# A change to a kernel

A Trainium2 kernel in raw Bass. Each change is traced through the code before it is run; then its result is given, and at the end why.

## The inputs

From the reference program:

~~~python
D_MODEL = 1024
BATCH = 1
SEQ = 512
DEPTH = 2
DEC_BATCH = 1
DEC_SEQ = 32
PAST_LEN = 512
CHUNK = 64
Q_BLOCK = 128
N_EVEN = (DEPTH + 1) // 2
N_ODD = DEPTH // 2
A_WIDTH = D_MODEL // 2
A_QK_DIM = 64
A_V_DIM = 2 * A_QK_DIM
A_HEADS = A_WIDTH // A_V_DIM
B_WIDTH = D_MODEL // 2
B_DK = 128
B_HEADS = B_WIDTH // B_DK
B_DV = B_WIDTH // B_HEADS
C_WIDTH = D_MODEL
C_DK = 128
C_DV = 128
C_HEADS = C_WIDTH // C_DK
CONV_W = 4
D_FF = 2816
EVEN_PROJ = 3 * A_WIDTH + 4 * B_WIDTH
ODD_PROJ = 4 * C_WIDTH + 2 * C_HEADS
NORM_EPS = 1e-6
DIFF_NORM_EPS = 1e-5
kernel_name = 'hybrid_streaming_encoder_step'
~~~

The reference program's inputs, by name, type and shape:

~~~text
x_prompt: float32 [1, 512, 1024]
x_sample: float32 [1, 32, 1024]
cache_attn_k: float32 [1, 1, 512, 4, 2, 64]
cache_attn_v: float32 [1, 1, 512, 4, 128]
state_hgrn: float32 [1, 1, 4, 128, 128]
state_delta: float32 [1, 1, 8, 128, 128]
cache_conv: float32 [1, 1, 3, 3072]
ffn1_norm: float32 [2, 1024]
ffn1_w_in: float32 [2, 1024, 5632]
ffn1_w_out: float32 [2, 2816, 1024]
mix_norm: float32 [2, 1024]
ffn2_norm: float32 [2, 1024]
ffn2_w_in: float32 [2, 1024, 5632]
ffn2_w_out: float32 [2, 2816, 1024]
even_w_in: float32 [1, 1024, 3584]
diff_lambda: float32 [1, 4, 64]
diff_norm: float32 [1, 128]
hgrn_lb_logits: float32 [2, 512]
hgrn_norm: float32 [1, 128]
even_w_out: float32 [1, 1024, 1024]
odd_w_in: float32 [1, 1024, 4112]
conv_w: float32 [1, 4, 3072]
delta_A_log: float32 [1, 8]
delta_dt_bias: float32 [1, 8]
delta_norm: float32 [1, 128]
odd_w_out: float32 [1, 1024, 1024]
final_norm: float32 [1024]
~~~

## The kernel

This version passes the check below. Parts that the changes do not touch are left out, as marked.

~~~python
import math
from contextlib import ExitStack
import numpy as np
import concourse.bass as bass
from concourse import mybir
F32 = mybir.dt.float32
F32R = mybir.dt.float32r
I32 = mybir.dt.int32
ACT = mybir.ActivationFunctionType
ALU = mybir.AluOpType
AX_X = mybir.AxisListType.X
ds = bass.ds
P = 128
D = 1024
KT = D // P
SEQ = 512
DEC = 32
T = SEQ + DEC
# ... lines 19 to 23 left out
FJ = FF // UW
PLAIN_PARTS = ((0, 8),)
OUT_PARTS = ((0, 8), (8, 16), (16, 22))
HEADS = 4
BLK = 128
NB = SEQ // BLK
LEVELS = 7
DEC_LEVELS = 5
# ... lines 32 to 38 left out
    def __init__(self, ctx, nc, name, credit=0):
        self.sem = ctx.enter_context(nc.semaphore(name))
        self.credit = credit
    def at(self, count):
        value = count + self.credit
        return max(value, 0) if isinstance(value, int) else value
# ... lines 45 to 51 left out
        half = 1 << l
        out[:, l, :] = (s // (2 * half) == t // (2 * half)) & ((s // half) % 2 == 0) & ((t // half) % 2 == 1)
    return out
def constants():
# ... lines 56 to 67 left out
    hmask = np.zeros((P, LEVELS, HEADS, 64), np.int32)
    for l in range(LEVELS):
        right = (np.arange(P) >> l) % 2 == 1
# ... lines 71 to 81 left out
class Overlay:
    def __init__(self, nc, start, end):
        self.nc, self.at, self.end = nc, start, end
    def buf(self, name, shape, dt=F32):
        size = 4 * int(np.prod(shape[1:]))
        where = self.at
        self.at += (size + 31) // 32 * 32
        assert self.at <= self.end, f"{name}: {self.at - self.end} bytes too many"
        return self.nc.alloc_sbuf_tensor_at(name, shape, dt, offset=where)
def program(nc, io, stop_after=None):
    with ExitStack() as ctx:
        build(nc, ctx, io)
def build(nc, ctx, io):
    def sb(name, shape, dt=F32):
        return ctx.enter_context(nc.sbuf_tensor(name, shape, dt))
    passed = {eng.engine: ctx.enter_context(nc.semaphore(f"passed_{name}"))
              for name, eng in (("act", nc.scalar), ("pool", nc.gpsimd), ("dve", nc.vector), ("pe", nc.tensor))}
    def set_apart(eng):
        eng.sem_inc(passed[eng.engine], 1)
    def sig(name, credit=0):
        return Sig(ctx, nc, name, credit)
# ... lines 103 to 109 left out
    ident = sb("ident", [P, P])
    ones = sb("ones", [P, P])
    COLS = 7 * KT + 7 * 24 + 8 + 3
    cols = sb("cols", [P, COLS])
    eps = sb("eps", [P, 2])
    adt = sb("adt", [P, 16])
    lamv = sb("lamv", [P, 8])
    ps = ctx.enter_context(nc.psum_tensor("ps", [P, 8, 512], F32))
# ... lines 118 to 120 left out
    LB = 7 * KT + 7 * 24
    G3 = LB + 8
    def halves(slot):
        return ps[:, 2 * slot:2 * slot + 2, 0:TH]
    def two(ap):
# ... lines 126 to 147 left out
    mixer = Overlay(nc, arena.at, top)
    mixh = mixer.buf("mixh", [P, KT, T], F32R)
    mixl = mixer.buf("mixl", [P, KT, T], F32R)
# ... lines 151 to 168 left out
    hb = hv.buf("hb", [P, 16, T])
    hstate = [hv.buf(f"hstate{s}", [P, HEADS, P]) for s in range(2)]
    hlb = hv.buf("hlb", [P, 12])
    asel = hv.buf("asel", [P, 4, 4])
    kbuf_at = Overlay(nc, arena.at + 4 * T * 4, mixer.at)
    kbuf = kbuf_at.buf("kbuf", [P, HEADS, T])
    hmask_at = Overlay(nc, arena.at + (KT + 4) * T * 4, mixer.at)
# ... lines 176 to 188 stand in the diff
    wab = dv.buf("wab", [P, KT, 16])
    wabg = dv.buf("wabg", [P, KT, 16])
# ... lines 191 to 236 left out
    hi_done = sig("hi_done", 2)
    lo_done = sig("lo_done", 2)
    unit_done = sig("unit_done", 2)
# ... lines 240 to 256 left out
    gate_psum = sig("gate_psum")
    up_psum = sig("up_psum")
    gate_scaled = sig("gate_scaled", 2)
    gate_silu = sig("gate_silu")
    gate_rstd = sig("gate_rstd")
    h_made = sig("h_made", 2)
# ... lines 263 to 266 left out
    proj_out = sig("proj_out", 4)
    gn_sq = sig("gn_sq")
    gn_psum = sig("gn_psum")
    gn_rms = sig("gn_rms")
    gn_step = sig("gn_step")
    gn_hi = sig("gn_hi")
    mix_ready = sig("mix_ready")
# ... lines 274 to 296 left out
    an_hi = sig("an_hi")
    att_mixed = sig("att_mixed")
# ... lines 299 to 316 stand in the diff
    ab_psum = sig("ab_psum")
    ab_row = sig("ab_row")
# ... lines 319 to 323 left out
    tap0 = sig("tap0", 2)
# ... lines 325 to 359 left out
    dl_oc = sig("dl_oc")
    dl_up = sig("dl_up")
    dl_s = sig("dl_s")
# ... lines 363 to 371 left out
    FFN_UNITS = 2 * FJ + 12
    U_FFN = [0, FFN_UNITS + 18, 2 * FFN_UNITS + 18, 3 * FFN_UNITS + 38]
    U_EVEN = FFN_UNITS
    U_ODD = 3 * FFN_UNITS + 18
    VECS = 17
    def split_hi(act, u, slot, kt=KT):
# ... lines 378 to 382 left out
    def split_lo(dve, u, slot, kt=KT):
# ... lines 384 to 386 left out
    def next_kt(parts, i):
        k0, k1 = parts[(i + 1) % len(parts)]
        return k1 - k0
    def mm3(pe_out, slot, k, c, rh, rl, rk, first, last):
        w_hi = wh[slot][:, k, c * P:(c + 1) * P]
        w_lo = wl[slot][:, k, c * P:(c + 1) * P]
        for a, (w, r) in enumerate(((w_hi, rh), (w_hi, rl), (w_lo, rh))):
            for b in range(2):
                ins = nc.tensor.matmul(ps[:, 2 * pe_out + b, 0:TH], w, r[:, rk, b * TH:(b + 1) * TH],
                                       start=first and a == 0, stop=last and a == 2)
        return ins
# ... lines 398 to 437 left out
    def ffn_in_pe(pe, f, n):
        u0 = U_FFN[f]
# ... lines 440 to 464 left out
    def ffn_in_act(act, f, n):
        u0, g0 = U_FFN[f], 2 * FJ * f
# ... lines 467 to 490 left out
    def ffn_in_dve(dve, f, n):
        u0, g0 = U_FFN[f], 2 * FJ * f
        def pair(j):
# ... lines 494 to 504 left out
            for c in range(2):
# ... lines 506 to 508 left out
                else:
                    dve.wait_ge(unit_done.sem, unit_done.at(u0 + 2 * j + 2))
                nc.vector.tensor_tensor(two(sq[c][:]), halves(2 + c), two(gbuf[c][:]), ALU.mult).then_inc(h_made.sem, 1)
            for c in range(2):
                dve.wait_ge(hh_ready.sem, hh_ready.at(g0 + 2 * j + c + 1))
                nc.vector.tensor_tensor(tile(hl, 2 * j + c), sq[c][:], tile(hh, 2 * j + c).bitcast(F32),
                                        ALU.subtract).then_inc(hl_ready.sem, 1)
# ... lines 516 to 522 stand in the diff
                    step = q * len(parts) + i
# ... lines 524 to 533 stand in the diff
                        if c == 0 and i == len(parts) - 1:
                            last.then_inc(res_psum.sem, 1)
                    last.then_inc(unit_done.sem, 1)
    def out_act(act, u0, parts, n, end):
        final = end
        def pair(jj, q, end):
# ... lines 540 to 589 left out
    def stream_ffn(sp, f, w_in, w_out):
        u0 = U_FFN[f]
# ... lines 592 to 602 left out
    def stream_plain(sp, u0, w, n_pairs, col=lambda j: 2 * UW * j):
# ... lines 604 to 636 left out
    def head_norm_act(act, g, src, work, src_ready, col, dst0, eps_i):
        src_ready(act)
        nc.scalar.activation(work, src, ACT.Square).then_inc(gn_sq.sem, 1)
        act.wait_ge(gn_psum.sem, gn_psum.at(g + 1))
        nc.scalar.activation(work.rearrange("p h (a b) -> p (h a) b", a=2), ps[:, :, 0:TH], ACT.Sqrt,
                             scale=1.0 / P, bias=eps[:, eps_i:eps_i + 1]).then_inc(gn_rms.sem, 1)
        act.wait_ge(gn_step.sem, gn_step.at(head_norm_steps(g)))
        nc.scalar.activation(mixh[:, dst0:dst0 + 4, :], work, ACT.Copy, scale=col).then_inc(gn_hi.sem, 1)
    def head_norm_steps(g):
        return 3 + 3 * g
    def head_norm_pe(pe, g, work, banks_free):
        pe.wait_ge(gn_sq.sem, gn_sq.at(g + 1))
        banks_free(pe)
        for h in range(HEADS):
            for b in range(2):
                ins = nc.tensor.matmul(ps[:, 2 * h + b, 0:TH], ones[:], work[:, h, b * TH:(b + 1) * TH],
                                       start=True, stop=True)
        ins.then_inc(gn_psum.sem, 1)
    def head_norm_dve(dve, g, src, work, col, dst0, gate=None):
        done = head_norm_steps(g)
        dve.wait_ge(gn_rms.sem, gn_rms.at(g + 1))
        first = done - (2 if gate is None else 3)
        nc.vector.reciprocal(work, work).then_inc(gn_step.sem, 1)
        dve.wait_ge(gn_step.sem, gn_step.at(first + 1))
        nc.vector.tensor_tensor(work, src, work, ALU.mult).then_inc(gn_step.sem, 1)
        if gate is not None:
            dve.wait_ge(gn_step.sem, gn_step.at(first + 2))
            nc.vector.tensor_tensor(work, work, gate, ALU.mult).then_inc(gn_step.sem, 1)
        dve.wait_ge(gn_hi.sem, gn_hi.at(g + 1))
        nc.vector.scalar_tensor_tensor(out=mixl[:, dst0:dst0 + 4, :], in0=work, scalar=col,
                                       in1=mixh[:, dst0:dst0 + 4, :].bitcast(F32), op0=ALU.mult,
                                       op1=ALU.subtract).then_inc(mix_ready.sem, 1)
# ... lines 669 to 977 left out
    def even_proj_act(act, n):
# ... lines 979 to 1005 left out
        act.wait_ge(proj_out.sem, proj_out.at(28))
        nc.scalar.activation(hb[:, 14:16, :], hb[:, 14:16, :], ACT.Silu).then_inc(hg_gate.sem, 1)
    def even_proj_dve(dve, n):
        def evac(tp):
            even_tile_done(dve, tp)
            nc.vector.tensor_tensor(two(even_dst(tp)), halves(tp % 2), two(rstd[:]), ALU.mult).then_inc(proj_out.sem, 1)
        def norm_mul(h):
            dve.wait_ge(an_wide.sem, an_wide.at(h + 1))
            nc.vector.tensor_tensor(two(att[:, 8 + h, :]), halves(3 - h % 2), two(att[:, h, :]), ALU.mult).then_inc(an_mul.sem, 1)
        def norm_lo(h):
# ... lines 1016 to 1022 stand in the diff
        dve.wait_ge(hg_prep.sem, hg_prep.at(1))
        nc.vector.memset(asel[:].rearrange("p a b -> p (a b)")[:, 0:16:5], 1.0).then_inc(hg_prep.sem, 1)
        for j in range(FIRST):
            split_lo(dve, U_EVEN + j + 1, (j + 1) % 2)
# ... lines 1027 to 1057 left out
        dve.wait_ge(hg_gate.sem, hg_gate.at(2))
        nc.vector.tensor_scalar(hlb[:, 8:12], hlb[:, 4:8], -1.0, 1.0, ALU.mult, ALU.add).then_inc(hg_prep.sem, 1)
        dve.wait_ge(hg_prep.sem, hg_prep.at(3))
        for h in range(HEADS):
            nc.vector.tensor_scalar(hb[:, 4 + h, :], hb[:, 4 + h, :], hlb[:, 8 + h:9 + h], hlb[:, 4 + h:5 + h],
                                    ALU.mult, ALU.add).then_inc(hg_prep.sem, 1)
        evac(2 * j)
        for h in range(HEADS):
            dve.wait_ge(hg_prep.sem, hg_prep.at(4 + h))
            nc.vector.tensor_scalar(kbuf[:, h, :], hb[:, 4 + h, :], -1.0, 1.0, ALU.mult, ALU.add).then_inc(hg_prep.sem, 1)
# ... lines 1068 to 1260 stand in the diff
    L2_ORDER = [8, 9, 10, 11, 0, 1, 2, 3, 12, 13, 14, 15, 4, 5, 6, 7]
    def odd_banks(i):
# ... lines 1263 to 1265 left out
    def odd_proj_pe(pe, n):
        def before_tile(i):
            if 3 <= i:
                last = i - 3 if i <= 24 else {25: 22}.get(i, i - 2)
                pe.wait_ge(proj_out.sem, proj_out.at(I_ODD + last + 1))
# ... lines 1271 to 1514 left out
        def __init__(self, b):
            self.b, self.dec = b, b == NB
            self.n = DEC if self.dec else BLK
            self.levels = DEC_LEVELS if self.dec else LEVELS
            self.state = sdec if self.dec else sprompt
# ... lines 1520 to 1523 left out
        def lev(self, l, g):
            return 2 * LEVELS * self.b + 2 * l + g + 1
        def lez(self, l, g):
            return 2 * (LEVELS - 1) * self.b + 2 * (l - 1) + g + 1
        def tokens(self, kind, g):
            c0 = 8 * kind + HEADS * g
            return db[:, c0:c0 + HEADS, self.b * BLK:self.b * BLK + self.n]
# ... lines 1531 to 1535 left out
    def bank(g, i, n, rows=P):
        return ps[0:rows, 4 * g + i, 0:HEADS * n].rearrange("p (h t) -> p h t", h=HEADS)
# ... lines 1538 to 1704 left out
    def odd_act(act, n):
# ... lines 1706 to 1715 left out
        act.wait_ge(dl_s.sem, dl_s.at(2 * NB))
        for g in GROUPS:
            act.dma_start(io["delta_prompt"][0, 0].rearrange("h d e -> d h e")[:, 4 * g:4 * g + 4, :], sprompt[g][:]).then_inc(dl_stored.sem, 16)
        delta_act(act, DBlock(NB))
        act.wait_ge(dl_s.sem, dl_s.at(2 * GB))
        for g in GROUPS:
            act.dma_start(io["delta_sample"][0, 0].rearrange("h d e -> d h e")[:, 4 * g:4 * g + 4, :], sdec[g][:]).then_inc(dl_stored.sem, 16)
        for g in range(2):
            head_norm_act(act, 1 + g, db[:, 4 * g:4 * g + 4, :], db[:, 8 + 4 * g:12 + 4 * g, :], lambda e: e.wait_ge(dl_oc.sem, dl_oc.at(2 * GB)),
                          cols[:, G3 + 2:G3 + 3], 4 * g, 0)
        act.wait_ge(dl_stored.sem, dl_stored.at(64))
    def odd_dve(dve, n):
        conv_dve(dve, n)
        dve.wait_ge(dl_tables.sem, dl_tables.at(32))
# ... lines 1730 to 1733 left out
        dve.wait_ge(dl_state_in.sem, dl_state_in.at(32))
        delta_dve(dve, DBlock(NB))
        dve.wait_ge(gate_done.sem, gate_done.at(8))
        for g in range(2):
            head_norm_dve(dve, 1 + g, db[:, 4 * g:4 * g + 4, :], db[:, 8 + 4 * g:12 + 4 * g, :], cols[:, G3 + 2:G3 + 3], 4 * g,
                          dgate[:, 4 * g:4 * g + 4, :])
    def odd_pool(pool):
        pool.wait_ge(l2_done.sem, l2_done.at(16))
        pool.wait_ge(dl_tables.sem, dl_tables.at(32))
        for b in range(GB):
            delta_pool(pool, DBlock(b))
    def odd_pe(pe, n):
        odd_proj_pe(pe, n)
        pe.wait_ge(proj_out.sem, proj_out.at(I_ODD + 32))
# ... lines 1748 to 1750 left out
            delta_pe(pe, DBlock(b))
        pe.wait_ge(dl_state_in.sem, dl_state_in.at(32))
        delta_pe(pe, DBlock(NB))
        for g in range(2):
            head_norm_pe(pe, 1 + g, db[:, 8 + 4 * g:12 + 4 * g, :],
                         lambda e: (e.wait_ge(dl_s.sem, dl_s.at(2 * GB)), e.wait_ge(gn_rms.sem, gn_rms.at(1 + g))))
        pe.wait_ge(gn_rms.sem, gn_rms.at(3))
    def load_pe(pe):
        pe.wait_ge(vec_loaded.sem, vec_loaded.at(16 * VECS))
        pe.wait_ge(consts_set.sem, consts_set.at(1))
        for m in range(KT):
            nc.tensor.transpose(ps[:, 6, 7 * m:7 * m + 7], rows_gain[:, m * P:(m + 1) * P], ident[0:7, 0:7])
        for m in range(24):
            nc.tensor.transpose(ps[:, 6, 7 * (KT + m):7 * (KT + m) + 7], rows_conv[:, m * P:(m + 1) * P], ident[0:7, 0:7])
        for m in range(4):
            nc.tensor.transpose(ps[:, 6, LB + 2 * m:LB + 2 * m + 2], rows_lb[:, m * P:(m + 1) * P], ident[0:2, 0:2])
        nc.tensor.transpose(ps[:, 6, G3:G3 + 3], rows_g3[:], ident[0:3, 0:3]).then_inc(cols_psum.sem, 1)
# ... lines 1768 to 1807 left out
    def output_pe(pe, n):
        def rows(b, r):
            for m in range(KT):
                ins = nc.tensor.transpose(ps[0:r, 2 * (b % 3) + m // 4, (m % 4) * P:(m % 4 + 1) * P],
                                          yt[:, m, b * P:b * P + r], ident[:])
            ins.then_inc(y_psum.sem, 1)
# ... lines 1814 to 1833 left out
    def output_act(act, n):
        act.wait_ge(ssq_psum.sem, ssq_psum.at(n + 1))
        nc.scalar.activation(ycol[:, 0:NB], ps[:, 6, 0:NB], ACT.Sqrt, scale=1.0 / D, bias=eps[:, 0:1])
        nc.scalar.activation(ycol[0:DEC, NB:NB + 1], ps[0:DEC, 6, NB:NB + 1], ACT.Sqrt, scale=1.0 / D,
                             bias=eps[0:DEC, 0:1]).then_inc(rms_ready.sem, 1)
        act.wait_ge(rstd_ready.sem, rstd_ready.at(n + 1))
        for i, (b, r) in enumerate(YB[0::2]):
            act.wait_ge(y_psum.sem, y_psum.at(b + 1))
            nc.scalar.activation(yout[b][0:r, :].rearrange("p (a n) -> p a n", a=2), y_banks(b, r), ACT.Copy,
                                 scale=ycol[0:r, b:b + 1]).then_inc(y_act.sem, 1)
# ... lines 1844 to 1855 left out
    def _(sp):
# ... lines 1857 to 1865 left out
        stream_plain(sp, U_ODD, io["odd_w_in"][0], 8)
        stream_plain(sp, U_ODD + 16, io["odd_w_out"][0], 2)
        stream_ffn(sp, 3, io["ffn2_w_in"][1], io["ffn2_w_out"][1])
# ... lines 1869 to 1875 stand in the diff
            for r, name in enumerate(("ffn1_norm", "mix_norm", "ffn2_norm")):
# ... lines 1877 to 1907 left out
    def _(pool):
# ... lines 1909 to 1920 left out
        ffn_in_pool(pool, 3, 5)
# ... lines 1922 to 1928 stand in the diff
        nc.vector.memset(ones[:], 1.0).then_inc(consts_set.sem, 1)
# ... lines 1930 to 1940 left out
        out_dve(dve, U_ODD + 16, 4, PLAIN_PARTS, 5, 1.0, False)
        ffn_in_dve(dve, 3, 5)
        out_dve(dve, U_FFN[3] + 2 * FJ, 5, OUT_PARTS, 6, 0.5, True)
# ... lines 1944 to 1957 stand in the diff
        out_pe(pe, U_FFN[2] + 2 * FJ, 3, OUT_PARTS, hh, hl, 4, hidden_ready(2))
        odd_pe(pe, 4)
        out_pe(pe, U_ODD + 16, 4, PLAIN_PARTS, mixh, mixl, 5, lambda e, k: e.wait_ge(mix_ready.sem, mix_ready.at(3)))
        ffn_in_pe(pe, 3, 5)
        out_pe(pe, U_FFN[3] + 2 * FJ, 5, OUT_PARTS, hh, hl, 6, hidden_ready(3))
        output_pe(pe, 6)
OUTPUTS = (
    ("y_prompt", (1, SEQ, D)), ("y_sample", (1, DEC, D)),
    ("k_prompt", (1, 1, SEQ, HEADS, 2, 64)), ("v_prompt", (1, 1, SEQ, HEADS, P)),
    ("hgrn_prompt", (1, 1, HEADS, P, P)), ("delta_prompt", (1, 1, 2 * HEADS, P, P)), ("conv_prompt", (1, 1, CONV - 1, 3 * D)),
# ... lines 1968 to 1970 left out
def kernel(**inputs):
# ... lines 1972 to 1975 left out
    io = {name: nc.dram_tensor(name, a.shape, mybir.dt.from_np(a.dtype), kind="ExternalInput").ap()
          for name, a in arrays.items()}
    io.update({name: nc.dram_tensor(name, shape, F32, kind="ExternalOutput").ap() for name, shape in OUTPUTS})
# ... lines 1979 to 1981 left out
~~~

## The check

Each version is built for the chip and then run in the instruction-level simulator with its race detector on. The run must end, and the outputs must be finite and agree with the reference within bounds. A version can fail by a data race, a semaphore race, a deadlock, NaN or inf, wrong values, a read of memory that it has not written, or a refusal by the build. The simulator fills memory that was never written with NaN and refuses most reads of bytes that still belong to an earlier tile.

## Change 1, to the kernel above

~~~diff
--- before.py
+++ after.py
@@ -176,13 +176,17 @@
     hmask = hmask_at.buf("hmask", [P, LEVELS * HEADS * 64], I32)
     an_row = sq[0][0:4, :]
     hw = Overlay(nc, norm_at.at, norm_end)
-    hk = [hw.buf(f"hk{s}", [P, HEADS, BLK]) for s in range(2)]
-    hq = [hw.buf(f"hq{s}", [P, HEADS, BLK]) for s in range(2)]
-    hvb = [hw.buf(f"hvb{s}", [P, HEADS, BLK]) for s in range(2)]
-    htot = [hw.buf(f"htot{s}", [P, 2 * HEADS * BLK]) for s in range(2)]
-    hs = [hw.buf(f"hs{s}", [P, HEADS, BLK]) for s in range(2)]
-    hkn = [hw.buf(f"hkn{s}", [P, HEADS, P]) for s in range(2)]
-    hvn = [hw.buf(f"hvn{s}", [P, HEADS, P]) for s in range(2)]
+    hw2 = Overlay(nc, mixer.at, mixer.at + 12 * T * 4)
+    chain_at = [hw, hw, hw, hw2, hw2]
+    hq = [chain_at[a].buf(f"hq{a}", [P, HEADS, DEC if a == NB else BLK]) for a in range(NB + 1)]
+    htot = [chain_at[a].buf(f"htot{a}", [P, HEADS * (DEC if a == NB else BLK)]) for a in range(NB + 1)]
+    hs = [chain_at[a].buf(f"hs{a}", [P, HEADS, BLK]) for a in range(NB + 1)]
+    hkn = [chain_at[a].buf(f"hkn{a}", [P, HEADS, P]) for a in range(NB + 1)]
+    hvn = [chain_at[a].buf(f"hvn{a}", [P, HEADS, P]) for a in range(NB + 1)]
+    hon = hw2.buf("hon", [P, HEADS, P])
+    hst = [hw.buf(f"hst{s}", [P, HEADS, P]) for s in range(2)] + [hw2.buf("hst2", [P, HEADS, P]), hstate[0]]
+    hsum = hw2.buf("hsum", [P, NB + 1, HEADS])
+    hroot = hw2.buf("hroot", [P, NB + 1, HEADS])
     dv = Overlay(nc, mixer.at, top)
     db = dv.buf("db", [P, 24, T])
     dtail = dv.buf("dtail", [P, 24, 6])
@@ -299,18 +303,32 @@
     hg_tables = sig("hg_tables")
     hg_gate = sig("hg_gate")
     hg_prep = sig("hg_prep")
-    hg_staged = sig("hg_staged")
-    hg_q = sig("hg_q", 1)
+    hg_q0 = sig("hg_q0")
+    hg_dg = sig("hg_dg")
+    hg_s0 = sig("hg_s0")
+    hg_lv = sig("hg_lv")
+    hg_q = sig("hg_q")
+    hg_s = sig("hg_s")
     hg_tot = sig("hg_tot")
     hg_k = sig("hg_k")
-    hg_psum = sig("hg_psum")
-    hg_s = sig("hg_s", 2)
-    hg_t = sig("hg_t")
-    hg_tn = sig("hg_tn")
+    hg_vt = sig("hg_vt")
+    hg_vn = sig("hg_vn")
+    hg_kt = sig("hg_kt")
+    hg_kn = sig("hg_kn")
+    hg_up = sig("hg_up")
+    hg_half = sig("hg_half")
+    hg_state = sig("hg_state")
     hg_o = sig("hg_o")
-    hg_oc = sig("hg_oc", 1)
-    hg_up = sig("hg_up", 1)
-    hg_state = sig("hg_state", 1)
+    hg_oc = sig("hg_oc")
+    hg_osq = sig("hg_osq")
+    hg_sum = sig("hg_sum")
+    hg_root = sig("hg_root")
+    hg_rec = sig("hg_rec")
+    hg_on = sig("hg_on")
+    hg_turn = sig("hg_turn")
+    hg_og = sig("hg_og")
+    hg_hi = sig("hg_hi")
+    hg_lo = sig("hg_lo")
     hg_stored = sig("hg_stored")
     ab_loaded = sig("ab_loaded")
     ab_gain = sig("ab_gain")
@@ -516,7 +534,7 @@
         pair(0)
         with dve.Fori(1, FJ) as j:
             pair(j)
-    def out_pe(pe, u0, o, parts, rh, rl, n, src_ready):
+    def out_pe(pe, u0, o, parts, rh, rl, n, src_ready, between=None):
         for jj in range(2):
             for q in range(2):
                 for i, (k0, k1) in enumerate(parts):
@@ -524,10 +542,20 @@
                     u = u0 + 2 * len(parts) * jj + step
                     slot = step % 2
                     pe.wait_ge(lo_done.sem, lo_done.at(u + 1))
+                    early = KT // 2 if between and jj == 0 and q == 0 else k0
+                    for c in range(2):
+                        if early == k0:
+                            break
+                        between(pe, c, False)
+                        for k in range(k0, early):
+                            if c == 0:
+                                src_ready(pe, k)
+                            mm3(2 * q + c, slot, k, c, rh, rl, k, k == 0, False)
+                        between(pe, c, True)
                     for c in range(2):
                         if i == 0:
                             pe.wait_ge(x_ready.sem, x_ready.at(8 * n + 4 * jj + 2 * q + c - 3))
-                        for k in range(k0, k1):
+                        for k in range(early, k1):
                             if jj == 0 and q == 0 and c == 0:
                                 src_ready(pe, k)
                             last = mm3(2 * q + c, slot, k - k0, c, rh, rl, k, k == 0, k == parts[-1][1] - 1)
@@ -1016,7 +1044,6 @@
             dve.wait_ge(an_hi.sem, an_hi.at(h + 1))
             nc.vector.scalar_tensor_tensor(out=mixl[:, h, :], in0=att[:, 8 + h, :], scalar=lamv[:, 6:7],
                                            in1=mixh[:, h, :].bitcast(F32), op0=ALU.mult, op1=ALU.subtract).then_inc(att_mixed.sem, 1)
-        nc.vector.memset(hstate[0][:], 0.0)
         nc.vector.memset(asel[:], 0.0).then_inc(hg_prep.sem, 1)
         lbr = cols[:, LB:LB + 8].rearrange("p (m r) -> p m r", r=2)
         nc.vector.tensor_tensor(hlb[:, 0:4], lbr[:, :, 0], lbr[:, :, 1], ALU.subtract)
@@ -1068,193 +1095,262 @@
         evac(2 * j + 1)
     def width(b):
         return P * (b + 1)
-    H_EV = 2 * (LEVELS + 1)
-    def spans(buf, n, half):
-        v = buf[:] if n == BLK else buf[:, :, 0:n]
-        return v.rearrange("p h (x two f) -> p h x two f", two=2, f=half)
-    def tot_off(l):
-        return HEADS * BLK * 2 - (HEADS * BLK * 2 >> l)
-    def level_total(a, n, l):
-        return htot[a][:, tot_off(l):tot_off(l) + HEADS * n // (1 << l)]
-    class HBlock:
-        def __init__(self, i):
-            self.dec = i is None
-            self.blocks = (0,) if self.dec else (0, 1)
-            self.n = DEC if self.dec else BLK
-            self.levels = DEC_LEVELS if self.dec else LEVELS
-            self.ev0 = 2 * H_EV if self.dec else H_EV * i
-            self.lv0 = 4 * LEVELS if self.dec else 2 * LEVELS * i
-            self.blk0 = NB if self.dec else 2 * i
-            self.state = hstate[1] if self.dec else hstate[0]
-        def ev(self, lev, a):
-            return self.ev0 + len(self.blocks) * lev + a + 1
-        def lv(self, l, a):
-            return self.lv0 + len(self.blocks) * l + a + 1
-        def tokens(self, buf, c0, a):
-            if self.dec:
-                return buf[:, c0:c0 + HEADS, SEQ:T]
-            return buf[:, c0:c0 + HEADS, ds((self.blk0 + a) * BLK, BLK)]
-    def hgrn_stage_act(act, hg):
-        for a in hg.blocks:
-            act.wait_ge(hg_q.sem, hg_q.at(hg.ev(-1, a) if hg.dec else hg.ev0))
-            set_apart(act)
-            act.wait_ge(hg_up.sem, hg_up.at(hg.blk0))
-            set_apart(act)
-            nc.scalar.activation(hk[a][:, :, 0:hg.n], hg.tokens(kbuf, 0, a), ACT.Copy)
-            nc.scalar.activation(level_total(a, hg.n, 0).rearrange("p (h t) -> p h t", h=HEADS), hg.tokens(hb, 4, a), ACT.Copy)
-            nc.scalar.activation(hvb[a][:, :, 0:hg.n], hg.tokens(hb, 8, a), ACT.Copy).then_inc(hg_staged.sem, 1)
-    def hgrn_block_act(act, hg):
-        hgrn_stage_act(act, hg)
-        n = hg.n
-        for a in hg.blocks:
-            act.wait_ge(hg_t.sem, hg_t.at(hg.blk0 + a + 1))
-            set_apart(act)
-            nc.scalar.activation(hkn[a][0:n], ps[0:n, 4 + a, :].rearrange("p (h d) -> p h d", h=HEADS), ACT.Copy)
-            nc.scalar.activation(hvn[a][0:n], ps[0:n, 6 + a, :].rearrange("p (h d) -> p h d", h=HEADS), ACT.Copy).then_inc(hg_tn.sem, 1)
-        for a in hg.blocks:
-            act.wait_ge(hg_o.sem, hg_o.at(hg.blk0 + a + 1))
-            set_apart(act)
-            nc.scalar.activation(hg.tokens(hb, 0, a), ps[:, 4 + a, 0:HEADS * n].rearrange("p (h t) -> p h t", h=HEADS),
-                                 ACT.Copy).then_inc(hg_oc.sem, 1)
-    def hgrn_block_pool(pool, hg):
-        for l in range(hg.levels):
-            half = 1 << l
-            for a in hg.blocks:
-                if l == 0:
-                    pool.wait_ge(hg_staged.sem, hg_staged.at(hg.blk0 + a + 1))
-                    set_apart(pool)
-                else:
-                    pool.wait_ge(hg_k.sem, hg_k.at(hg.lv(l - 1, a)))
-                    set_apart(pool)
-                nblk = HEADS * hg.n // (2 * half)
-                t = level_total(a, hg.n, l).rearrange("p (x two) -> p x two", two=2)
-                nc.gpsimd.tensor_tensor(level_total(a, hg.n, l + 1), t[:, :, 0], t[:, :, 1], ALU.mult).then_inc(hg_tot.sem, 1)
-                pool.wait_ge(hg_psum.sem, hg_psum.at(hg.ev(l + 1, a)))
-                set_apart(pool)
-                left = spans(hk[a], hg.n, half)[:, :, :, 0, :]
-                right_tot = t.rearrange("p (h x) two -> p h x two", h=HEADS)[:, :, :, 1:2].broadcast_to([P, HEADS, nblk // HEADS, half])
-                nc.gpsimd.tensor_tensor(left, left, right_tot, ALU.mult).then_inc(hg_k.sem, 1)
-    def hgrn_block_dve(dve, hg):
-        n = hg.n
-        for a in hg.blocks:
-            dve.wait_ge(hg_staged.sem, hg_staged.at(hg.blk0 + a + 1))
-            nc.vector.tensor_tensor(hq[a][:, :, 0:n], hg.tokens(hb, 0, a), hg.tokens(hb, 4, a), ALU.mult).then_inc(hg_q.sem, 1)
-        for a in hg.blocks:
-            dve.wait_ge(hg_psum.sem, hg_psum.at(hg.ev(0, a)))
-            nc.vector.tensor_tensor(hs[a][0:n, :, 0:n], ps[0:n, 2 * a, 0:HEADS * n].rearrange("p (h t) -> p h t", h=HEADS),
-                                    ident[0:n, 0:n].unsqueeze(1).broadcast_to([n, HEADS, n]), ALU.mult).then_inc(hg_s.sem, 1)
-        for l in range(hg.levels):
-            half = 1 << l
-            for a in hg.blocks:
-                dve.wait_ge(hg_psum.sem, hg_psum.at(hg.ev(l + 1, a)))
-                if l:
-                    dve.wait_ge(hg_tot.sem, hg_tot.at(hg.lv(l - 1, a)))
-                dve.wait_ge(hg_q.sem, hg_q.at(hg.ev(l, a)))
-                t = level_total(a, n, l).rearrange("p (h x two) -> p h x two", h=HEADS, two=2)
-                nblk = n // (2 * half)
-                right = spans(hq[a], n, half)[:, :, :, 1, :]
-                nc.vector.tensor_tensor(right, right, t[:, :, :, 0:1].broadcast_to([P, HEADS, nblk, half]),
-                                        ALU.mult).then_inc(hg_q.sem, 1)
-                dve.wait_ge(hg_s.sem, hg_s.at(hg.ev(l, a)))
-                set_apart(dve)
-                mask = hmask[0:n, l * HEADS * 64:(l + 1) * HEADS * 64].rearrange("p (h t) -> p h t", h=HEADS)[:, :, 0:n // 2]
-                src = ps[0:n, 2 * a + (l + 1) % 2, 0:HEADS * n // 2].rearrange("p (h t) -> p h t", h=HEADS)
-                if n == BLK:
-                    out = spans_p(hs[a], n, half)[:, :, 1, :]
-                    nc.vector.copy_predicated(out, mask.rearrange("p h (x f) -> p (h x) f", f=half),
-                                              src.rearrange("p h (x f) -> p (h x) f", f=half)).then_inc(hg_s.sem, 1)
-                else:
-                    for h in range(HEADS):
-                        out = hs[a][0:n, h, 0:n].rearrange("p (x two f) -> p x two f", two=2, f=half)[:, :, 1, :]
-                        ins = nc.vector.copy_predicated(out, mask[:, h, :].rearrange("p (x f) -> p x f", f=half),
-                                                        src[:, h, :].rearrange("p (x f) -> p x f", f=half))
-                    ins.then_inc(hg_s.sem, 1)
-        for a in hg.blocks:
-            tot = level_total(a, n, hg.levels)
-            if hg.dec:
-                st0 = 8
-            else:
-                st0 = 2 * hg.blk0
-            dve.wait_ge(hg_o.sem, hg_o.at(hg.blk0 + a + 1))
-            dve.wait_ge(hg_tot.sem, hg_tot.at(hg.lv(hg.levels - 1, a)))
-            nc.vector.tensor_tensor(hg.state[:], hg.state[:], tot.unsqueeze(2).broadcast_to([P, HEADS, P]), ALU.mult).then_inc(hg_state.sem, 1)
-            dve.wait_ge(hg_state.sem, hg_state.at(st0 + 2 * a + 1))
-            dve.wait_ge(hg_up.sem, hg_up.at(hg.blk0 + a + 1))
-            nc.vector.tensor_tensor(hg.state[:], hg.state[:], ps[:, 6 + a, :].rearrange("p (h e) -> p h e", h=HEADS),
-                                    ALU.add).then_inc(hg_state.sem, 1)
-    def spans_p(buf, n, half):
-        return buf[0:n].rearrange("p h (x two f) -> p (h x) two f", two=2, f=half)
-    def hgrn_block_pe(pe, hg):
-        n = hg.n
-        for a in hg.blocks:
-            pe.wait_ge(hg_staged.sem, hg_staged.at(hg.blk0 + a + 1))
-            pe.wait_ge(hg_s.sem, hg_s.at(hg.ev0))
-            for h in range(HEADS):
-                ins = nc.tensor.matmul(ps[0:n, 2 * a, h * n:(h + 1) * n], hk[a][:, h, 0:n],
-                                       hg.tokens(hb, 0, a)[:, h, :], start=True, stop=True)
-            ins.then_inc(hg_psum.sem, 1)
-        for l in range(hg.levels):
-            half = 1 << l
-            for a in hg.blocks:
-                pe.wait_ge(hg_q.sem, hg_q.at(hg.ev(l, a)))
-                if l:
-                    pe.wait_ge(hg_k.sem, hg_k.at(hg.lv(l - 1, a)))
-                    pe.wait_ge(hg_s.sem, hg_s.at(hg.ev(l - 1, a)))
-                right = spans(hq[a], n, half)[:, :, :, 1, :]
-                for h in range(HEADS):
-                    ins = nc.tensor.matmul(ps[0:n, 2 * a + (l + 1) % 2, h * (n // 2):(h + 1) * (n // 2)], hk[a][:, h, 0:n],
-                                           right[:, h, :, :], start=True, stop=True)
-                ins.then_inc(hg_psum.sem, 1)
-        for a in hg.blocks:
-            pe.wait_ge(hg_k.sem, hg_k.at(hg.lv(hg.levels - 1, a)))
-            pe.wait_ge(hg_oc.sem, hg_oc.at(hg.blk0))
-            pe.wait_ge(hg_state.sem, hg_state.at(8 if hg.dec else 2 * hg.blk0))
-            for h in range(HEADS):
-                nc.tensor.transpose(ps[0:n, 4 + a, h * P:(h + 1) * P], hk[a][:, h, 0:n], ident[:])
-            for h in range(HEADS):
-                ins = nc.tensor.transpose(ps[0:n, 6 + a, h * P:(h + 1) * P], hvb[a][:, h, 0:n], ident[:])
-            ins.then_inc(hg_t.sem, 1)
-        for a in hg.blocks:
-            pe.wait_ge(hg_tn.sem, hg_tn.at(hg.blk0 + a + 1))
-            pe.wait_ge(hg_s.sem, hg_s.at(hg.ev(hg.levels, a)))
-            pe.wait_ge(hg_q.sem, hg_q.at(hg.ev(hg.levels, a)))
-            pe.wait_ge(hg_state.sem, hg_state.at(8 if hg.dec else 2 * hg.blk0 + 2 * a))
-            for h in range(HEADS):
-                nc.tensor.matmul(ps[:, 4 + a, h * n:(h + 1) * n], hvn[a][0:n, h, :], hs[a][0:n, h, 0:n], start=True, stop=False)
-                ins = nc.tensor.matmul(ps[:, 4 + a, h * n:(h + 1) * n], hg.state[:, h, :], hq[a][:, h, 0:n], start=False, stop=True)
-            ins.then_inc(hg_o.sem, 1)
-            for h in range(HEADS):
-                ins = nc.tensor.matmul(ps[:, 6 + a, h * P:(h + 1) * P], hkn[a][0:n, h, :], hvn[a][0:n, h, :], start=True, stop=True)
-            ins.then_inc(hg_up.sem, 1)
+    SAMPLE = NB
+    CHAINS = range(NB + 1)
+    H_ORDER = [0, SAMPLE, 1, 2, 3]
+    HGAIN = cols[:, G3 + 1:G3 + 2]
+    class HChain:
+        def __init__(self, a):
+            self.a = a
+            self.n = DEC if a == SAMPLE else BLK
+            self.levels = DEC_LEVELS if a == SAMPLE else LEVELS
+            self.turn = H_ORDER.index(a) + 1
+        def lev(self, l):
+            if l < 0:
+                return 0
+            return 5 * l + self.a + 1 if l < DEC_LEVELS else 5 * DEC_LEVELS + 4 * (l - DEC_LEVELS) + self.a + 1
+        def tokens(self, buf, c0):
+            return buf[:, c0:c0 + HEADS, self.a * BLK:self.a * BLK + self.n]
+        def rows(self):
+            return hon[0:DEC] if self.a == SAMPLE else self.tokens(hb, 8)
+        def total(self, l):
+            if l == 0:
+                return self.tokens(hb, 4)
+            at = HEADS * (self.n - (self.n >> (l - 1)))
+            return htot[self.a][:, at:at + HEADS * (self.n >> l)].rearrange("p (h x) -> p h x", h=HEADS)
+        def bank(self, i, m, rows=None):
+            return ps[0:rows or self.n, i, 0:HEADS * m].rearrange("p (h t) -> p h t", h=HEADS)
+        def halves(self, buf, half):
+            return buf.rearrange("p h (x two f) -> p h x two f", two=2, f=half)
+    hchains = [HChain(a) for a in CHAINS]
+    def hgrn_levels():
+        for l in range(LEVELS):
+            for hg in hchains:
+                if l < hg.levels:
+                    yield l, hg
+    def hgrn_pool(pool):
+        pool.wait_ge(hg_prep.sem, hg_prep.at(3 + 2 * HEADS))
+        pool.wait_ge(att_mixed.sem, att_mixed.at(HEADS))
+        pool.wait_ge(unit_done.sem, unit_done.at(U_EVEN + 14))
+        for l, hg in hgrn_levels():
+            if l:
+                pool.wait_ge(hg_tot.sem, hg_tot.at(hg.lev(l - 1)))
+            t = hg.total(l).rearrange("p h (x two) -> p h x two", two=2)
+            nc.gpsimd.tensor_tensor(hg.total(l + 1), t[:, :, :, 0], t[:, :, :, 1], ALU.mult).then_inc(hg_tot.sem, 1)
+            if l:
+                pool.wait_ge(hg_k.sem, hg_k.at(hg.lev(l - 1)))
+            pool.wait_ge(hg_lv.sem, hg_lv.at(hg.lev(l)))
+            left = hg.halves(hg.tokens(kbuf, 0), 1 << l)[:, :, :, 0, :]
+            nc.gpsimd.tensor_tensor(left, left, t[:, :, :, 1:2].broadcast_to([P, HEADS, hg.n >> (l + 1), 1 << l]),
+                                    ALU.mult).then_inc(hg_k.sem, 1)
     def hgrn_act(act):
-        act.wait_ge(hg_prep.sem, hg_prep.at(3 + 2 * HEADS))
-        with act.Fori(0, NB // 2) as i:
-            hgrn_block_act(act, HBlock(i))
-        hgrn_block_act(act, HBlock(None))
-        act.wait_ge(hg_state.sem, hg_state.at(8))
-        act.dma_start(io["hgrn_prompt"][0, 0].rearrange("h d e -> d h e"), hstate[0][:]).then_inc(hg_stored.sem, 16)
-        act.wait_ge(hg_state.sem, hg_state.at(10))
+        act.wait_ge(att_mixed.sem, att_mixed.at(HEADS))
+        for hg in hchains:
+            act.wait_ge(hg_vt.sem, hg_vt.at(hg.a + 1))
+            nc.scalar.activation(hvn[hg.a][0:hg.n], hg.bank(5 + hg.a % 3, P), ACT.Copy).then_inc(hg_vn.sem, 1)
+        for hg in hchains:
+            act.wait_ge(hg_kt.sem, hg_kt.at(hg.a + 1))
+            nc.scalar.activation(hkn[hg.a][0:hg.n], hg.bank(hg.a, P), ACT.Copy).then_inc(hg_kn.sem, 1)
+        def out(hg):
+            act.wait_ge(hg_o.sem, hg_o.at(hg.turn))
+            nc.scalar.activation(hg.rows(), hg.bank(hg.a, P), ACT.Copy).then_inc(hg_oc.sem, 1)
+            act.wait_ge(hg_oc.sem, hg_oc.at(hg.turn))
+            nc.scalar.activation(hs[hg.a][0:hg.n], hg.rows(), ACT.Square).then_inc(hg_osq.sem, 1)
+        def root(hg):
+            act.wait_ge(hg_sum.sem, hg_sum.at(hg.turn))
+            nc.scalar.activation(hroot[0:hg.n, hg.a, :], hsum[0:hg.n, hg.a, :], ACT.Sqrt, scale=1.0 / P,
+                                 bias=eps[0:hg.n, 0:1]).then_inc(hg_root.sem, 1)
+        def high(hg):
+            act.wait_ge(hg_og.sem, hg_og.at(hg.turn))
+            nc.scalar.activation(hg.tokens(mixh, 4), hq[hg.a][:], ACT.Copy, scale=HGAIN).then_inc(hg_hi.sem, 1)
+        c0, cs, c1, c2, c3 = [hchains[a] for a in H_ORDER]
+        out(c0)
+        out(cs)
+        root(c0)
+        out(c1)
+        root(cs)
+        out(c2)
+        root(c1)
+        out(c3)
+        root(c2)
+        high(c0)
+        root(c3)
+        act.wait_ge(hg_state.sem, hg_state.at(5))
+        act.dma_start(io["hgrn_prompt"][0, 0].rearrange("h d e -> d h e"), hst[3][:]).then_inc(hg_stored.sem, 16)
         act.dma_start(io["hgrn_sample"][0, 0].rearrange("h d e -> d h e"), hstate[1][:]).then_inc(hg_stored.sem, 16)
-        head_norm_act(act, 0, hb[:, 0:4, :], hb[:, 4:8, :], lambda e: e.wait_ge(hg_oc.sem, hg_oc.at(NB + 1)), cols[:, G3 + 1:G3 + 2], 4, 0)
-        act.wait_ge(hg_stored.sem, hg_stored.at(32))
+        for hg in (cs, c1, c2, c3):
+            high(hg)
     def hgrn_dve(dve):
         dve.wait_ge(hg_tables.sem, hg_tables.at(32))
-        with dve.Fori(0, NB // 2) as i:
-            hgrn_block_dve(dve, HBlock(i))
-        hgrn_block_dve(dve, HBlock(None))
-        head_norm_dve(dve, 0, hb[:, 0:4, :], hb[:, 4:8, :], cols[:, G3 + 1:G3 + 2], 4, hb[:, 12:16, :])
-    def hgrn_pool(pool):
-        with pool.Fori(0, NB // 2) as i:
-            hgrn_block_pool(pool, HBlock(i))
-        hgrn_block_pool(pool, HBlock(None))
+        dve.wait_ge(hg_gate.sem, hg_gate.at(4))
+        dve.wait_ge(unit_done.sem, unit_done.at(U_EVEN + 14))
+        for hg in hchains:
+            nc.vector.tensor_tensor(hq[hg.a][:], hg.tokens(hb, 0), hg.total(0), ALU.mult).then_inc(hg_q0.sem, 1)
+        for hg in hchains:
+            dve.wait_ge(hg_dg.sem, hg_dg.at(hg.a + 1))
+            nc.vector.tensor_tensor(hs[hg.a][0:hg.n, :, 0:hg.n], hg.bank(hg.a, hg.n),
+                                    ident[0:hg.n, 0:hg.n].unsqueeze(1).broadcast_to([hg.n, HEADS, hg.n]), ALU.mult).then_inc(hg_s0.sem, 1)
+        for l, hg in hgrn_levels():
+            n, half = hg.n, 1 << l
+            dve.wait_ge(hg_lv.sem, hg_lv.at(hg.lev(l)))
+            dve.wait_ge(hg_s0.sem, hg_s0.at(hg.a + 1))
+            dve.wait_ge(hg_s.sem, hg_s.at(hg.lev(l - 1)))
+            mask = hmask[0:n, l * HEADS * 64:(l + 1) * HEADS * 64].rearrange("p (h t) -> p h t", h=HEADS)[:, :, 0:n // 2]
+            scores = hg.bank(hg.a, n // 2)
+            if n == BLK:
+                out = hs[hg.a][0:n].rearrange("p h (x two f) -> p (h x) two f", two=2, f=half)[:, :, 1, :]
+                nc.vector.copy_predicated(out, mask.rearrange("p h (x f) -> p (h x) f", f=half),
+                                          scores.rearrange("p h (x f) -> p (h x) f", f=half)).then_inc(hg_s.sem, 1)
+            else:
+                for h in range(HEADS):
+                    out = hs[hg.a][0:n, h, 0:n].rearrange("p (x two f) -> p x two f", two=2, f=half)[:, :, 1, :]
+                    ins = nc.vector.copy_predicated(out, mask[:, h, :].rearrange("p (x f) -> p x f", f=half),
+                                                    scores[:, h, :].rearrange("p (x f) -> p x f", f=half))
+                ins.then_inc(hg_s.sem, 1)
+            if l:
+                dve.wait_ge(hg_tot.sem, hg_tot.at(hg.lev(l - 1)))
+            dve.wait_ge(hg_q0.sem, hg_q0.at(hg.a + 1))
+            dve.wait_ge(hg_q.sem, hg_q.at(hg.lev(l - 1)))
+            right = hg.halves(hq[hg.a][:], half)[:, :, :, 1, :]
+            t = hg.total(l).rearrange("p h (x two) -> p h x two", two=2)
+            nc.vector.tensor_tensor(right, right, t[:, :, :, 0:1].broadcast_to([P, HEADS, n // (2 * half), half]),
+                                    ALU.mult).then_inc(hg_q.sem, 1)
+        def state(k, hg, old, new, bank):
+            if old is not None:
+                dve.wait_ge(hg_tot.sem, hg_tot.at(hg.lev(hg.levels - 1)))
+                dve.wait_ge(hg_state.sem, hg_state.at(k - 1))
+                if hg.a == SAMPLE:
+                    dve.wait_ge(hg_o.sem, hg_o.at(hg.turn))
+                nc.vector.tensor_tensor(new[:], old[:], hg.total(hg.levels).broadcast_to([P, HEADS, P]), ALU.mult).then_inc(hg_half.sem, 1)
+                dve.wait_ge(hg_half.sem, hg_half.at(k - 1))
+                dve.wait_ge(hg_up.sem, hg_up.at(k))
+                nc.vector.tensor_tensor(new[:], new[:], hg.bank(bank, P, P), ALU.add).then_inc(hg_state.sem, 1)
+            else:
+                dve.wait_ge(hg_up.sem, hg_up.at(k))
+                nc.vector.tensor_copy(new[:], hg.bank(bank, P, P)).then_inc(hg_state.sem, 1)
+        def total_sq(hg):
+            dve.wait_ge(hg_osq.sem, hg_osq.at(hg.turn))
+            nc.vector.reduce_sum(hsum[0:hg.n, hg.a, :], hs[hg.a][0:hg.n], AX_X).then_inc(hg_sum.sem, 1)
+        def scale(hg):
+            dve.wait_ge(hg_root.sem, hg_root.at(hg.turn))
+            nc.vector.reciprocal(hroot[0:hg.n, hg.a, :], hroot[0:hg.n, hg.a, :]).then_inc(hg_rec.sem, 1)
+            dve.wait_ge(hg_rec.sem, hg_rec.at(hg.turn))
+            nc.vector.tensor_tensor(hg.rows(), hg.rows(), hroot[0:hg.n, hg.a, :].unsqueeze(2).broadcast_to([hg.n, HEADS, P]),
+                                    ALU.mult).then_inc(hg_on.sem, 1)
+        def gate(hg):
+            dve.wait_ge(hg_turn.sem, hg_turn.at(hg.turn))
+            nc.vector.tensor_tensor(hq[hg.a][:], hg.bank(turn_bank(hg), hg.n, P), hg.tokens(hb, 12), ALU.mult).then_inc(hg_og.sem, 1)
+        def low(hg):
+            dve.wait_ge(hg_hi.sem, hg_hi.at(hg.turn))
+            nc.vector.scalar_tensor_tensor(out=hg.tokens(mixl, 4), in0=hq[hg.a][:], scalar=HGAIN,
+                                           in1=hg.tokens(mixh, 4).bitcast(F32), op0=ALU.mult, op1=ALU.subtract).then_inc(hg_lo.sem, 1)
+        c0, cs, c1, c2, c3 = [hchains[a] for a in H_ORDER]
+        state(1, c0, None, hst[0], 5)
+        state(2, c1, hst[0], hst[1], 6)
+        state(3, c2, hst[1], hst[2], 7)
+        total_sq(c0)
+        state(4, c3, hst[2], hst[3], 5)
+        state(5, cs, hstate[1], hstate[1], 6)
+        total_sq(cs)
+        scale(c0)
+        total_sq(c1)
+        scale(cs)
+        total_sq(c2)
+        scale(c1)
+        gate(c0)
+        total_sq(c3)
+        scale(c2)
+        gate(cs)
+        gate(c1)
+        low(c0)
+        scale(c3)
+        gate(c2)
+        low(cs)
+        low(c1)
+        gate(c3)
+        low(c2)
+        low(c3)
+    def turn_bank(hg):
+        return (5, 6, 7, 4, 5)[hg.turn - 1]
     def hgrn_pe(pe):
         pe.wait_ge(proj_out.sem, proj_out.at(28))
         pe.wait_ge(an_mul.sem, an_mul.at(HEADS))
-        with pe.Fori(0, NB // 2) as i:
-            hgrn_block_pe(pe, HBlock(i))
+        pe.wait_ge(hg_prep.sem, hg_prep.at(3 + 2 * HEADS))
+        for hg in hchains:
+            for h in range(HEADS):
+                ins = nc.tensor.matmul(hg.bank(hg.a, hg.n)[:, h, :], hg.tokens(kbuf, 0)[:, h, :], hg.tokens(hb, 0)[:, h, :],
+                                       start=True, stop=True)
+            ins.then_inc(hg_dg.sem, 1)
+        def turn_v(hg):
+            if hg.a >= 3:
+                pe.wait_ge(hg_vn.sem, hg_vn.at(hg.a - 2))
+            for h in range(HEADS):
+                ins = nc.tensor.transpose(hg.bank(5 + hg.a % 3, P)[:, h, :], hg.tokens(hb, 8)[:, h, :], ident[:])
+            ins.then_inc(hg_vt.sem, 1)
+        for l, hg in hgrn_levels():
+            if l == 0:
+                turn_v(hg)
+                pe.wait_ge(hg_q0.sem, hg_q0.at(hg.a + 1))
+                pe.wait_ge(hg_s0.sem, hg_s0.at(hg.a + 1))
+            else:
+                pe.wait_ge(hg_q.sem, hg_q.at(hg.lev(l - 1)))
+                pe.wait_ge(hg_k.sem, hg_k.at(hg.lev(l - 1)))
+                pe.wait_ge(hg_s.sem, hg_s.at(hg.lev(l - 1)))
+            right = hg.halves(hq[hg.a][:], 1 << l)[:, :, :, 1, :]
+            for h in range(HEADS):
+                ins = nc.tensor.matmul(hg.bank(hg.a, hg.n // 2)[:, h, :], hg.tokens(kbuf, 0)[:, h, :], right[:, h, :, :], start=True, stop=True)
+            ins.then_inc(hg_lv.sem, 1)
+        for hg in hchains:
+            pe.wait_ge(hg_k.sem, hg_k.at(hg.lev(hg.levels - 1)))
+            pe.wait_ge(hg_s.sem, hg_s.at(hg.lev(hg.levels - 1)))
+            for h in range(HEADS):
+                ins = nc.tensor.transpose(hg.bank(hg.a, P)[:, h, :], hg.tokens(kbuf, 0)[:, h, :], ident[:])
+            ins.then_inc(hg_kt.sem, 1)
+        def update(hg, bank):
+            pe.wait_ge(hg_kn.sem, hg_kn.at(hg.a + 1))
+            pe.wait_ge(hg_vn.sem, hg_vn.at(NB + 1))
+            for h in range(HEADS):
+                ins = nc.tensor.matmul(hg.bank(bank, P, P)[:, h, :], hkn[hg.a][0:hg.n, h, :], hvn[hg.a][0:hg.n, h, :], start=True, stop=True)
+            ins.then_inc(hg_up.sem, 1)
+        def output(hg, state):
+            pe.wait_ge(hg_kn.sem, hg_kn.at(hg.a + 1))
+            pe.wait_ge(hg_q.sem, hg_q.at(hg.lev(hg.levels - 1)))
+            for h in range(HEADS):
+                ins = nc.tensor.matmul(hg.bank(hg.a, P)[:, h, :], hs[hg.a][0:hg.n, h, 0:hg.n], hvn[hg.a][0:hg.n, h, :],
+                                       start=True, stop=state is None)
+                if state is not None:
+                    ins = nc.tensor.matmul(hg.bank(hg.a, P)[:, h, :], hq[hg.a][:, h, :], state[:, h, :], start=False, stop=True)
+            ins.then_inc(hg_o.sem, 1)
+        c0, cs, c1, c2, c3 = [hchains[a] for a in H_ORDER]
+        update(c0, 5)
+        update(c1, 6)
+        update(c2, 7)
+        output(c0, None)
         pe.wait_ge(hg_tables.sem, hg_tables.at(32))
-        hgrn_block_pe(pe, HBlock(None))
-        head_norm_pe(pe, 0, hb[:, 4:8, :], lambda e: (e.wait_ge(hg_oc.sem, hg_oc.at(NB + 1)), e.wait_ge(hg_state.sem, hg_state.at(10))))
+        output(cs, hstate[1])
+        pe.wait_ge(hg_state.sem, hg_state.at(1))
+        update(c3, 5)
+        output(c1, hst[0])
+        pe.wait_ge(hg_state.sem, hg_state.at(2))
+        update(cs, 6)
+        output(c2, hst[1])
+        pe.wait_ge(hg_state.sem, hg_state.at(3))
+        output(c3, hst[2])
+    def hgrn_between(pe, c, done):
+        if done:
+            hgrn_turns(pe, c)
+        else:
+            pe.wait_ge(hg_oc.sem, hg_oc.at(3 if c == 0 else 5))
+    def hgrn_turns(pe, c):
+        for a in H_ORDER[0:2] if c == 0 else H_ORDER[2:]:
+            hg = hchains[a]
+            pe.wait_ge(hg_on.sem, hg_on.at(hg.turn))
+            pe.wait_ge(hg_state.sem, hg_state.at(5))
+            if hg.turn == 5:
+                pe.wait_ge(hg_og.sem, hg_og.at(1))
+            for h in range(HEADS):
+                ins = nc.tensor.transpose(hg.bank(turn_bank(hg), hg.n, P)[:, h, :], hg.rows()[:, h, :], ident[0:hg.n, 0:hg.n])
+            ins.then_inc(hg_turn.sem, 1)
     I_ODD = 28
     GB = NB + 1
     TOK0 = [b * P for b in range(NB)] + [T - P]
@@ -1869,7 +1965,7 @@
         output_sp(sp)
     @block.scalar
     def _(act):
-        for s in (hi_done, tap0, hg_oc):
+        for s in (hi_done, tap0):
             s.credit_by(act)
         act.dma_start(ident[:], io["c_ident"]).then_inc(vec_loaded.sem, 16)
         for l in range(2):
@@ -1922,7 +2018,7 @@
         feed_pool(pool, 6)
     @block.vector
     def _(dve):
-        for s in (lo_done, gate_scaled, h_made, proj_out, hg_s, hg_q, hg_state):
+        for s in (lo_done, gate_scaled, h_made, proj_out):
             s.credit_by(dve)
         nc.vector.memset(eps[:, 0:1], NORM_EPS)
         nc.vector.memset(eps[:, 1:2], DIFF_EPS)
@@ -1944,14 +2040,14 @@
         output_dve(dve, 6)
     @block.tensor
     def _(pe):
-        for s in (unit_done, hg_up):
+        for s in (unit_done,):
             s.credit_by(pe)
         load_pe(pe)
         ffn_in_pe(pe, 0, 0)
         out_pe(pe, U_FFN[0] + 2 * FJ, 0, OUT_PARTS, hh, hl, 1, hidden_ready(0))
         even_proj_pe(pe, 1)
         hgrn_pe(pe)
-        out_pe(pe, U_EVEN + 14, 1, PLAIN_PARTS, mixh, mixl, 2, lambda e, k: (e.wait_ge(mix_ready.sem, mix_ready.at(1)), e.wait_ge(att_mixed.sem, att_mixed.at(4))))
+        out_pe(pe, U_EVEN + 14, 1, PLAIN_PARTS, mixh, mixl, 2, lambda e, k: e.wait_ge(att_mixed.sem, att_mixed.at(k + 1)) if k < HEADS else e.wait_ge(hg_lo.sem, hg_lo.at(NB + 1)), hgrn_between)
         ffn_in_pe(pe, 1, 2)
         out_pe(pe, U_FFN[1] + 2 * FJ, 2, OUT_PARTS, hh, hl, 3, hidden_ready(1))
         ffn_in_pe(pe, 2, 3)
~~~

### Trace

1. The hunks, in order.
 - Buffers: `hk`, `hvb` and the two-slot sets go. Five chains of `hq/htot/hs/hkn/hvn` are added over `hw` and `hw2`, with `hon`, `hst`, `hsum`, `hroot`.
 - Semaphores: `hg_staged`, `hg_psum`, `hg_t`, `hg_tn` go, new `hg_*` signals come, and credits are dropped.
 - `out_pe` gains `between`.
 - The `hstate[0]` memset goes.
 - The HGRN section is rewritten for all four engines. Its calls to `head_norm_act/dve/pe` with g = 0 disappear.
 - Credit lists shrink on ACT, DVE and PE.
 - The even `out_pe` waits on `att_mixed` and `hg_lo` instead of `mix_ready`.

2. Space. Each of chains 0 to 2 takes 5 × 2048 = 10240 bytes, so `hw` holds 30720 + 2 × 2048 = 34816 against 32768 before. `norm_end` stands in left-out lines, so that limit cannot be formed. `hw2` holds 10240 for chain 3, then 512 + 512 + 3 × 2048 = 7168 for the sample, 2048 for `hon`, 2048 for `hst2`, and 96 + 96. That is 21696 of 12 × 544 × 4 = 26112, so it fits.

3. `htot` indices. `at = HEADS * (n - (n >> (l - 1)))`. For n = 128, l = 1 starts at 0 with 256 values. l = 4 starts at 4·(128−16) = 448 with 32. l = 7 starts at 504 with 4, ending at 508 of 512. For n = 32, l = 5 starts at 4·30 = 120 with 4, ending at 124 of 128. In bounds.

4. Level counts. `lev(0)` gives 1 to 5, `lev(4)` gives 21 to 25, and `lev(5)` gives 26 to 29 for chains 0 to 3. `lev(6)` gives 30 to 33. `hgrn_levels` yields in that same order and drops the sample at l = 5, so each increment lands on its named value.

5. Can a level matmul overwrite scores still being read? Bank a takes diagonal, levels and key transpose. PE waits `hg_s0.at(a+1)` at l = 0 and `hg_s.at(hg.lev(l - 1))` later, and both increments sit on the DVE reads of that bank. The Pool multiply of `left` in `kbuf` waits `hg_lv.at(hg.lev(l))`, which covers PE's read. DVE's write of `right` follows its own wait on the same `hg_lv`. Closed.

6. V transposes use banks 5 + a % 3: 5, 6, 7, 5, 6. Chain 3 waits `hg_vn.at(1)` and chain 4 waits `hg_vn.at(2)`, matching the reused banks. Updates wait `hg_vn.at(5)`, so banks 5 to 7 are free. `update(c3, 5)` follows `hg_state.at(1)` and `update(cs, 6)` follows `hg_state.at(2)`. Closed.

7. State chain. `state(1)` copies, so `hst[0]` needs no memset. For k = 2, `hg_half.at(1)`; for k = 5, `hg_half.at(4)`. Four scalings occur, so the numbers match. The in-place sample scaling waits `hg_o.at(2)`, which covers PE's read of `hstate[1]`. PE reaches `update(cs, 6)` without needing state 5. No cycle.

8. Norm order. ACT's `out` waits `hg_o` 1 to 5, and PE issues outputs in that turn order. The Square overwrites `hs[a]` only after `hg_o`, when PE has read it. `rows()` writes `hb[:, 8:12]` after V transposes that the `hg_vn` chain has seen complete. ACT's `high(c0)` needs `hg_og` 1, which needs turn 1, which needs `hg_on` 1 and `hg_state` 5. DVE reaches `gate(c0)` after `scale(c1)`, whose `root(c1)` ACT issues before `high(c0)`. Closed.

9. `between`. For c = 0 PE waits `hg_oc.at(3)`: chains 0, sample and 1, so banks 0 and 1 are free. For c = 1 it waits 5, freeing 2 and 3. Turned outputs go to 5, 6, 7, 4, 5; bank 4 was evacuated at turn 2, and the second use of 5 waits `hg_og.at(1)`. `mm3` starts each pair once, at k = 0, and `range(early, k1)` continues at 4 without `start`. The wait `lo_done.at(u + 1)` now precedes the turns. Whether DVE raises it before `hgrn_dve` stands in left-out lines.

10. Now the waits belonging to the removed calls. The g = 0 `head_norm_*` trio was the first user of `gn_sq`, `gn_psum`, `gn_rms`, `gn_step`, `gn_hi` and `mix_ready`. All are declared as `sig(...)` with no credit. Are the later users renumbered? The diff has no hunk between the HGRN section and the block functions, and `odd_act`, `odd_dve`, `odd_pe` still pass `1 + g`.

11. First odd trip, g argument 1. ACT runs `nc.scalar.activation(work, src, ACT.Square).then_inc(gn_sq.sem, 1)`, raising `gn_sq` from 0 to 1. It then waits `gn_psum.at(g + 1)`, which is 2. PE in `head_norm_pe` waits `gn_sq.at(g + 1)`, which is 2, while the value is 1. The second Square stands behind ACT's wait in ACT's own stream, so it never comes. PE's `gn_psum` increment stands behind PE's wait.

12. Could another source supply the missing count? In the version that passes, g = 0 waited for exactly 1 on `gn_sq` and `gn_psum`, and g = 1 for 2. Hidden extra increments would have let the g = 0 waits pass before their producers. The attention norm visible in `norm_mul` and `norm_lo` uses `an_*` and `att_mixed`. Nothing replaces the removed increment.

13. The other waits agree. DVE needs `gn_rms.at(2)` with 0 present. PE's `banks_free` needs `gn_rms.at(1)`, formerly the HGRN norm's. ACT would need `gn_step.at(6)`, yet the first odd norm alone makes 3. The odd `out_pe` needs `mix_ready.at(3)`, but only two increments remain. So the stop does not depend on timing.

14. Weighing. The HGRN rewrite itself closed on every traced bank, buffer and count; its `norm_end` space and `lo_done` order are unseen. The cycle between ACT on `gn_psum` ≥ 2 and PE on `gn_sq` ≥ 2 in the odd layer's head norm is certain on every schedule. The forecast is a deadlock.

Verdict before the run: it deadlocks (chance of passing: 3 in 100).

### Result

The version failed with a data race.

~~~text
RaceCondition: Single-core race (core 0)
WRITE(gbuf0_62) without proper synchronization with prior op READ(hstate1_87) that updates hg_stored to 32, but this WRITE only waited on hg_stored >= 0. The prior op is SDMA packets on HWDGE queue of Activation (qActDynamicHW) engines 0,1,2,3,4,5,6,7,8,9,10,11,12,13,14,15 (#39 on engine 0).
Prior Instruction I-1351 : ACT DMACopy out=[dt.float32@hgrn_sample_set:[[128, 128], [16384, 4], [1, 128]]] in=[dt.float32@hstate1_87_set:[[512, 128], [128, 4], [1, 128]]] queue=qActDynamicHW mode=Copy oob_is_err=True cce_op=AluOpType.bypass single_packet=False ant_dge_precooked=True  update:S[hg_stored]+=16
Current Instruction I-5006 : DVE TensorTensor wait:S[gate_psum]>=12 out=[dt.float32@gbuf0_62_set:[[544, 128], [1, 544]]] in=[dt.float32@ps_set:[[4096, 128], [512, 2], [1, 272]], dt.float32@rstd_set:[[544, 128], [1, 544]]] op=AluOpType.mult  update:S[gate_scaled]++1
~~~

## Trying a fix

The message pairs two operations: ACT's DMA I-1351, which reads `hstate[1]` and raises `hg_stored` to 32, and DVE's I-5006, which writes `gbuf0` and has seen only `hg_stored` ≥ 0. The two buffers evidently share bytes. Each of the two stores in `hgrn_act` adds 16, and the change deleted the only printed wait, `hg_stored.at(32)`, together with the `head_norm_act` call above it. The store's read must be finished before later work writes the shared bytes. The wait therefore returns at the end of `hgrn_act`, where it stood in the passing version and after all `high` calls.

The deleted calls leave a second fault, found in steps 10 to 13: the odd norms still count from 1. They are renumbered 0 and 1, with their closing waits at 2.

~~~diff
--- before.py
+++ after.py
@@ -1181,4 +1181,5 @@
         for hg in (cs, c1, c2, c3):
             high(hg)
+        act.wait_ge(hg_stored.sem, hg_stored.at(32))
     def hgrn_dve(dve):
         dve.wait_ge(hg_tables.sem, hg_tables.at(32))
@@ -1818,5 +1819,5 @@
             act.dma_start(io["delta_sample"][0, 0].rearrange("h d e -> d h e")[:, 4 * g:4 * g + 4, :], sdec[g][:]).then_inc(dl_stored.sem, 16)
         for g in range(2):
-            head_norm_act(act, 1 + g, db[:, 4 * g:4 * g + 4, :], db[:, 8 + 4 * g:12 + 4 * g, :], lambda e: e.wait_ge(dl_oc.sem, dl_oc.at(2 * GB)),
+            head_norm_act(act, g, db[:, 4 * g:4 * g + 4, :], db[:, 8 + 4 * g:12 + 4 * g, :], lambda e: e.wait_ge(dl_oc.sem, dl_oc.at(2 * GB)),
                           cols[:, G3 + 2:G3 + 3], 4 * g, 0)
         act.wait_ge(dl_stored.sem, dl_stored.at(64))
@@ -1832,5 +1833,5 @@
         dve.wait_ge(gate_done.sem, gate_done.at(8))
         for g in range(2):
-            head_norm_dve(dve, 1 + g, db[:, 4 * g:4 * g + 4, :], db[:, 8 + 4 * g:12 + 4 * g, :], cols[:, G3 + 2:G3 + 3], 4 * g,
+            head_norm_dve(dve, g, db[:, 4 * g:4 * g + 4, :], db[:, 8 + 4 * g:12 + 4 * g, :], cols[:, G3 + 2:G3 + 3], 4 * g,
                           dgate[:, 4 * g:4 * g + 4, :])
     def odd_pool(pool):
@@ -1849,7 +1850,7 @@
         delta_pe(pe, DBlock(NB))
         for g in range(2):
-            head_norm_pe(pe, 1 + g, db[:, 8 + 4 * g:12 + 4 * g, :],
-                         lambda e: (e.wait_ge(dl_s.sem, dl_s.at(2 * GB)), e.wait_ge(gn_rms.sem, gn_rms.at(1 + g))))
-        pe.wait_ge(gn_rms.sem, gn_rms.at(3))
+            head_norm_pe(pe, g, db[:, 8 + 4 * g:12 + 4 * g, :],
+                         lambda e: (e.wait_ge(dl_s.sem, dl_s.at(2 * GB)), e.wait_ge(gn_rms.sem, gn_rms.at(g))))
+        pe.wait_ge(gn_rms.sem, gn_rms.at(2))
     def load_pe(pe):
         pe.wait_ge(vec_loaded.sem, vec_loaded.at(16 * VECS))
@@ -2054,5 +2055,5 @@
         out_pe(pe, U_FFN[2] + 2 * FJ, 3, OUT_PARTS, hh, hl, 4, hidden_ready(2))
         odd_pe(pe, 4)
-        out_pe(pe, U_ODD + 16, 4, PLAIN_PARTS, mixh, mixl, 5, lambda e, k: e.wait_ge(mix_ready.sem, mix_ready.at(3)))
+        out_pe(pe, U_ODD + 16, 4, PLAIN_PARTS, mixh, mixl, 5, lambda e, k: e.wait_ge(mix_ready.sem, mix_ready.at(2)))
         ffn_in_pe(pe, 3, 5)
         out_pe(pe, U_FFN[3] + 2 * FJ, 5, OUT_PARTS, hh, hl, 6, hidden_ready(3))
~~~

ACT passes 32 only after both state stores have landed, and its later splits likely carry that order to PE and then to DVE's `gbuf` write, as in the passing version. The two odd norms then reach 1 and 2 on each `gn_*` count, 3 and 6 on `gn_step`, and 2 on `mix_ready`, so the deadlock goes too. A left-out wait on the old counts, or a later overlay race that the first stop hid, remains the main risk. Chance of passing: 77 in 100.

The patched version passed the check.

The run confirms that the restored wait and the renumbered norms pass together; the patched version was not run on a chip. It cures the race by ordering the landed stores before later work. The renumbering was not tested alone, and the path through ACT's splits was a guess at left-out lines. ACT gives up overlapping its later work with the stores. A DVE wait at the end of `hgrn_dve` would order the `gbuf0` write directly.

## Why change 1 failed

The Trainium skill's DMA page gives the rule: only the full semaphore count shows that a DMA's data has landed, so here DVE's write to the bytes that the store reads must be ordered after that count. Before the change, ACT's closing wait in `hgrn_act` protected them, and increments of ACT after it, which stand in left-out lines, carried that order to DVE's next FFN.

On a chip the late read is equally unordered. With a store that usually finishes within microseconds, actual corruption is possible rather than certain.

The trace in hindsight. No step visited `hg_stored`. Step 10 lists the waits lost with the g = 0 calls, but considers only `gn_*` and `mix_ready`. Step 7 followed `hstate[1]` only as far as PE's read and never to its store. The printed diff shows two `then_inc(hg_stored.sem, 16)` and no wait on them in the new code, although the odd layer keeps `act.wait_ge(dl_stored.sem, dl_stored.at(64))`. The overlap of `hstate[1]` with `gbuf0` is not printed, but an overlay buffer with an outstanding store was reason enough to ask.

Steps 11 to 13 hold by the printed counts, and the patched version renumbers those calls. No run reached the deadlock itself. Step 14 and the verdict are wrong to forecast it as the result: the odd layer lies after FFN 1, where `gate_psum` reaches 12 and DVE already writes the bytes again.

To carry over. When a removed block carries a wait for a DMA store out of a buffer whose bytes are written again later, under its own name or an overlaid one, check that an engine's next write to those bytes is still ordered after the store's full count. Rank that race by program position against any later deadlock.
